# A change to a kernel

A Trainium2 kernel in Tile. Each change is traced through the code before it is run; then its result is given, and at the end why.

## The inputs

From the reference program:

~~~python
D_MODEL = 1024
BATCH = 1
SEQ = 2048
DEPTH = 2
DEC_BATCH = 1
DEC_SEQ = 32
PAST_LEN = 1024
CHUNK = 64
PLE_DIM = 256
D_BRANCH = D_MODEL // 2
CONV_A = 3
CONV_B = 31
C_HEADS = 4
C_CHUNK = 128
D_HEADS = 8
D_HEAD_DIM = D_BRANCH // D_HEADS
Q_BLOCK = 128
N_AB_LAYERS = (DEPTH + 1) // 2
N_CD_LAYERS = DEPTH // 2
AB_IN = 7 * D_BRANCH
CD_IN = 7 * D_BRANCH
EPS = 1e-6
kernel_name = 'hybrid_conv_sgmlp_stickbreak_stream_step'
_first_inputs = setup_inputs
_narrow_inputs = setup_inputs
~~~

The reference program's inputs, by name, type and shape:

~~~text
x_prompt: float32 [1, 2048, 1024]
x_sample: float32 [1, 32, 1024]
state_a_conv: float32 [1, 1, 2, 512]
state_b_conv: float32 [1, 1, 30, 512]
cache_d_k: float32 [1, 1, 1024, 8, 64]
cache_d_v: float32 [1, 1, 1024, 8, 64]
p_prompt: float32 [2, 1, 2048, 256]
p_sample: float32 [2, 1, 32, 256]
norm_g: float32 [2, 1024]
ple_gate: float32 [2, 1024, 1024]
ple_proj: float32 [2, 256, 1024]
ab_w_in: float32 [1, 1024, 3584]
a_conv_w: float32 [1, 3, 512]
b_conv_w: float32 [1, 31, 512]
b_ln_g: float32 [1, 512]
b_ln_b: float32 [1, 512]
ab_w_out: float32 [1, 1024, 1024]
cd_w_in: float32 [1, 1024, 3584]
c_ln_g: float32 [1, 512]
c_ln_b: float32 [1, 512]
c_ws: float32 [1, 4, 128, 128]
c_b: float32 [1, 4, 128]
cd_w_out: float32 [1, 1024, 1024]
final_g: float32 [1024]
~~~

## The kernel

This version passes the check below. Parts that the changes do not touch are left out, as marked.

~~~python
from collections import deque
from contextlib import ExitStack
import concourse.bass as bass
import concourse.tile as tile
from concourse import mybir
from concourse.masks import make_identity
F32 = mybir.dt.float32
F32R = mybir.dt.float32r
BF16 = mybir.dt.bfloat16
AF = mybir.ActivationFunctionType
ALU = mybir.AluOpType
PSUM = bass.MemoryType.PSUM
DRAM = bass.MemoryType.DRAM
P = 128
EPS = 1e-6
T = 2080
CW = (352, 352, 352, 352, 352, 320)
LC = (0, 352, 704, 0, 352, 704)
HC = ((0, 1, 2), (3, 4, 5))
HW_ = (1056, 1024)
HOFF = (0, 1056)
CMAX = 352
# ... lines 23 to 35 left out
K_NG, K_FG, K_CB, K_CA, K_BG, K_BB, K_CG, K_CBB = 0, 16, 24, 148, 160, 164, 168, 172
K_N = 176
# ... lines 38 to 56 left out
class Build:
    def __init__(self, tc, I, O):
        self.tc, self.nc, self.I, self.O = tc, tc.nc, I, O
        self.ready = set()
        self.lanes = []
        self.done_use = set()
        self.slots = {}
# ... lines 64 to 71 left out
    def need(self, *keys):
        n = 0
        for key in keys:
            while key not in self.ready:
                moved = bool(self.later)
                self.flush(True)
                moved |= self.pump()
                n += 1
                assert moved and n < 20000, f"nothing brings {key}"
    def drain(self, lane):
# ... lines 82 to 85 left out
    def lane(self, rate, *gens):
        l = Lane(rate)
        for g in gens:
            l.add(g)
        self.lanes.append(l)
        return l
# ... lines 92 to 102 left out
    def flush(self, all_=False):
        while self.later and (all_ or self.later[0][0] <= self.nstep):
            _, out, in_, key = self.later.popleft()
            self.nc.sync.dma_start(out, in_)
            if key is not None:
                self.ready.add(key)
    def split(self, hi, lo, src):
        self.nc.scalar.copy(hi, src)
        self.nc.vector.tensor_sub(lo, src, hi.bitcast(F32))
# ... lines 112 to 120 left out
    def tmp(self, tag, w, dt=F32, bufs=None):
        kw = {} if bufs is None else {"bufs": bufs}
        pool = self.tq if tag in ("sg", "zz") else self.tp
        t = pool.tile([P, CMAX], dt, tag=tag, name=tag, **kw)
        return t[:, :w]
    def plan(self, phases):
        steps, n = [], 0
        self.wsrc = []
        for ph, (half, srcs) in enumerate(phases):
# ... lines 130 to 139 left out
        for s, (ph, m, i, ci) in enumerate(steps):
            last[i] = s
            lastuse[(ph, ci)] = s
        self.steps = steps
        self.after = {}
# ... lines 145 to 149 left out
        self.wt, self.wf = {}, {}
# ... lines 151 to 154 left out
                t = self.wp.tile([P, 4, P], F32, tag="wf", name=f"wf{i}_{k}", bufs=2)
# ... lines 156 to 166 left out
    def run_phase(self, ph, epi, upto=99):
        nc = self.nc
        while self.steps and self.steps[0][0] == ph and self.steps[0][1] < upto:
            _, m, i, ci = self.steps.pop(0)
            self.need(("op", ph, ci))
            half = self.half_of[ph]
            c = HC[half][ci]
            w = CW[c]
            wt, x = self.wt[i], self.slots[(ph, ci)]
            self.pre(ph, m, c)
            ps = self.pm.tile([P, 512], F32, tag="mm", name="mm")[:, :w]
            n = 0
            for k in range(8):
                for a, b in ((0, 0), (0, 1), (1, 0)):
                    nc.tensor.matmul(ps, wt[:, a, k, :], x[:, b, k, :w], start=(n == 0), stop=(n == 23))
# ... lines 182 to 184 left out
            epi(m, c, w, ps)
            s = self.nstep
            self.nstep += 1
            for k in self.userel.get(s, ()):
                self.done_use.add(k)
                self.slots.pop(k)
            for i2 in self.after.get(s, ()):
                self.wconv(i2)
            self.flush()
            self.tick()
    def pre(self, ph, m, c):
        f = self.rowsrc.get(ph)
# ... lines 197 to 205 stand in the diff
        t = self.sp.tile([P, 2, 8, CMAX], F32R, tag="op", name=f"op{ph}_{ci}", bufs=3)
        self.slots[(ph, ci)] = t
        return t
    def prep_sbuf(self, ph, half, name):
        for ci in range(3):
            c = HC[half][ci]
            w = CW[c]
            while (ph - 1, ci) not in self.done_use:
                yield
            x = self.slot(ph, ci)
            for k in range(0, 8, 2):
                while (name, half, k, c) not in self.ready or (name, half, k + 1, c) not in self.ready:
                    yield
                src = self.R[:, k : k + 2, LC[c] : LC[c] + w]
                self.split(x[:, 0, k : k + 2, :w], x[:, 1, k : k + 2, :w], src)
                yield
            self.ready.add(("op", ph, ci))
    def prep_dram(self, ph, half, src, cond=None, norm=None):
        nc = self.nc
        pieces = [(ci, k) for ci in range(3) for k in range(0, 8, 2)]
        st = {}
# ... lines 227 to 269 stand in the diff
        self.rsqrt(out, ps, w)
    def start(self):
        nc, I = self.nc, self.I
        with ExitStack() as es:
            q = es.enter_context(self.tc.tile_pool(name="q0", bufs=1, reuse_waits="tile"))
            xl = {}
            def xload(c):
                t = q.tile([P, 8, CMAX], F32, tag="xs", name="xs", bufs=2)[:, :, : CW[c]]
                nc.sync.dma_start(t, I["x"][c][:, :, : CW[c]])
                xl[c] = t
            def stats():
                for c in range(6):
                    w = CW[c]
                    x = xl.pop(c)
# ... lines 284 to 290 stand in the diff
                        else:
                            nc.gpsimd.tensor_add(a, a, sq)
                        yield
                    nc.gpsimd.tensor_add(acc, a[:, 0], a[:, 1])
                    for _ in range(4):
                        yield
                    r = self.rp.tile([P, CMAX], F32, tag=f"r{c}", name=f"rstd0_{c}")[:, :w]
                    self.rstd[(0, c)] = r
                    self.rms(acc, r, w)
                    yield
                    if c < 3:
                        s = self.slot(0, c)
                        for k in range(0, 8, 2):
                            for d in range(2):
                                g = K_NG + k + d
                                nc.vector.scalar_tensor_tensor(
                                    out=x[:, k + d], in0=x[:, k + d], scalar=self.kc[:, g : g + 1], in1=r,
                                    op0=ALU.mult, op1=ALU.mult)
                            self.split(s[:, 0, k : k + 2, :w], s[:, 1, k : k + 2, :w], x[:, k : k + 2])
                            yield
                        self.ready.add(("op", 0, c))
                    if c + 2 < 6:
# ... lines 313 to 326 stand in the diff
                if n < len(seq):
                    l, c = seq[n]
                    f = q.tile([P, 2, CMAX], F32, tag="pf", name="pf", bufs=2)[:, :, : CW[c]]
                    nc.sync.dma_start(f, I["p"][l, c][:, :, : CW[c]])
                    pf[n] = f
            def pconv(n):
                if n < len(seq):
                    w = CW[seq[n][1]]
                    t = q.tile([P, 2, 2, CMAX], F32R, tag="pt", name="pt", bufs=2)
# ... lines 336 to 360 stand in the diff
                        self.tick()
                        if n == 8 and m == 0:
                            self.wload(0)
                        if n == 9 and m < 3:
                            self.wconv(m)
# ... lines 366 to 373 stand in the diff
        ph = 0 if half == 0 else 3
        q, R = self.l0p, self.R
        NP = 1024
        U, prod, sg = {}, {}, {}
        def segs(c, w, hist):
            lc = LC[c]
# ... lines 380 to 395 left out
        def pieces(hist):
# ... lines 397 to 399 left out
        def conv_b_dve(j):
            while ("u", j) not in self.ready:
                yield
            u = U[j]
            n = NP + 62 if half == 0 else NP
            acc = self.pacc.tile([P, 1536], F32, tag="acc", name="acc")
            wb = K_CB + 31 * j
            nc.vector.tensor_scalar(out=acc[:, :n], in0=u[:, 0:n], scalar1=self.kc[:, wb : wb + 1], scalar2=None, op0=ALU.mult)
            yield
            for t in range(1, 30):
                nc.vector.scalar_tensor_tensor(out=acc[:, :n], in0=u[:, t : t + n], scalar=self.kc[:, wb + t : wb + t + 1],
                                               in1=acc[:, :n], op0=ALU.mult, op1=ALU.add)
                yield
            for a, b, d in pieces(30):
                nc.vector.scalar_tensor_tensor(out=R[:, 4 + j, d : d + b - a], in0=u[:, 30 + a : 30 + b],
                                               scalar=self.kc[:, wb + 30 : wb + 31], in1=acc[:, a:b], op0=ALU.mult, op1=ALU.add)
            self.ready.add(("conv", j))
            yield
        def conv_b_pool(j):
            while ("u", j) not in self.ready:
                yield
            u = U[j]
            n = NP + 62 if half == 0 else NP
            wb = K_CB + 31 * j
            for a, b, d in pieces(30):
                nc.scalar.activation(R[:, 4 + j, d : d + b - a], u[:, a:b], AF.Copy, scale=self.kc[:, wb : wb + 1])
            yield
            for t in range(1, 31):
                f = q.tile([P, NP + 62], F32, tag="cv", name="cvt", bufs=2)
                nc.scalar.activation(f[:, :n], u[:, t : t + n], AF.Copy, scale=self.kc[:, wb + t : wb + t + 1])
                for a, b, d in pieces(30):
                    nc.gpsimd.tensor_add(R[:, 4 + j, d : d + b - a], R[:, 4 + j, d : d + b - a], f[:, a:b])
                yield
            self.ready.add(("conv", j))
            yield
        def conv_a(j):
# ... lines 436 to 438 left out
            f = q.tile([P, NP + 62], F32, tag="cv", name="cva", bufs=2)
            nc.vector.tensor_scalar(out=f[:, :n], in0=p[:, 0:n], scalar1=self.kc[:, wa : wa + 1], scalar2=None, op0=ALU.mult)
            nc.vector.scalar_tensor_tensor(out=f[:, :n], in0=p[:, 1 : 1 + n], scalar=self.kc[:, wa + 1 : wa + 2],
                                           in1=f[:, :n], op0=ALU.mult, op1=ALU.add)
# ... lines 443 to 452 stand in the diff
            for j in range(4):
                s = self.tmp("sg", w, bufs=self.nsg)
                nc.scalar.activation(s, v[:, j], AF.Sigmoid, bias=self.kc[:, K_BB + j : K_BB + j + 1], scale=self.kc[:, K_BG + j : K_BG + j + 1])
                nc.gpsimd.tensor_scalar(out=v[:, j], in0=v[:, j], scalar1=self.kc[:, K_BG + j : K_BG + j + 1],
                                        scalar2=self.kc[:, K_BB + j : K_BB + j + 1], op0=ALU.mult, op1=ALU.add)
                nc.gpsimd.tensor_mul(v[:, j], v[:, j], s)
                yield
            self.ready.add(("ln", half, c))
        def epi(m, c, w, ps):
            kind, j = AB_ORDER[m]
            col = LC[c]
            lastc = c == HC[half][2]
            if kind == "b_glu":
                s = self.tmp("sg", w, bufs=self.nsg)
                nc.scalar.activation(s, ps, AF.Sigmoid)
                sg[(j, c)] = s
            elif kind == "b_val":
                if j not in U:
                    U[j] = q.tile([P, NP + 92], F32, tag="u", name=f"u{j}", bufs=4)
                    init_row(U[j], j, 30, self.keep_b[:, j], I["sb"][:, j])
                s = sg.pop((j, c))
                for a, b, d in segs(c, w, 30):
                    nc.vector.tensor_mul(U[j][:, d : d + b - a], ps[:, a:b], s[:, a:b])
# ... lines 476 to 482 left out
            elif kind == "a_c":
                if j not in prod:
                    prod[j] = q.tile([P, NP + 36], F32, tag="prod", name=f"prod{j}", bufs=2)
                    init_row(prod[j], j, 2, self.keep_a[:, j], I["sa"][:, j])
                s = sg.pop((j, c))
                for a, b, d in segs(c, w, 2):
                    nc.vector.tensor_mul(prod[j][:, d : d + b - a], ps[:, a:b], s[:, a:b])
# ... lines 490 to 492 left out
            elif kind == "a_z":
                s = self.tmp("sg", w, bufs=self.nsg)
                nc.scalar.activation(s, ps, AF.Sigmoid)
                z = self.tmp("zz", w, bufs=2)
                nc.vector.tensor_mul(z, ps, s)
                nc.gpsimd.tensor_mul(R[:, j, col : col + w], R[:, j, col : col + w], z)
            elif kind == "a_b":
                nc.vector.tensor_mul(R[:, j, col : col + w], ps, R[:, j, col : col + w])
                self.ready.add(("cat", half, j, c))
            else:
                self.need(("ln", half, c))
                s = self.tmp("sg", w, bufs=self.nsg)
                nc.scalar.activation(s, ps, AF.Sigmoid)
                z = self.tmp("zz", w, bufs=2)
                nc.vector.tensor_mul(z, ps, s)
                nc.vector.tensor_mul(R[:, 4 + j, col : col + w], R[:, 4 + j, col : col + w], z)
                self.ready.add(("cat", half, 4 + j, c))
# ... lines 510 to 519 stand in the diff
        nc = self.nc
        def t(tag):
            return self.lp.tile([P, CMAX], F32, tag=tag, name=tag, bufs=2)[:, :w]
        a, b = t("l1"), t("l2")
# ... lines 524 to 529 stand in the diff
        nc.tensor.matmul(ps, self.on512, a, start=True, stop=True)
        for j in range(4):
            nc.vector.tensor_sub(v[:, j], v[:, j], ps)
        yield
        a = t("l1")
# ... lines 535 to 542 left out
        ps = self.stat_tile()[:, :w]
        nc.tensor.matmul(ps, self.on512, a, start=True, stop=True)
        r = t("l2")
        self.rsqrt(r, ps, w)
# ... lines 547 to 549 left out
    def out_proj(self, ph, half):
        nc, R = self.nc, self.R
        def epi(m, c, w, ps):
            col = LC[c]
            nc.vector.tensor_add(R[:, m, col : col + w], ps, self.rows.pop((ph, m, c)))
            self.ready.add(("h1", half, m, c))
        self.run_phase(ph, epi)
    def gate(self, ph, half, lay):
        nc, R = self.nc, self.R
        acc = {}
        def fin(c, w, a):
            for _ in range(2 if half == 1 and lay == 1 and c == 5 else 6):
                yield
            if lay == 0:
                r = self.rp.tile([P, CMAX], F32, tag=f"r{c}", name=f"rstd1_{c}")[:, :w]
                self.rstd[(1, c)] = r
                self.rms(a, r, w)
                self.ready.add(("rstd1", c))
                yield
                return
            r = a
# ... lines 571 to 577 stand in the diff
                        out=t[:, d], in0=R[:, k + d, LC[c] : LC[c] + w], scalar=self.kc[:, g : g + 1], in1=r,
                        op0=ALU.mult, op1=ALU.mult)
                o = HOFF[half] + LC[c]
                self.store(self.O["y"][:, k : k + 2, o : o + w], t, 0)
                yield
        def epi(m, c, w, ps):
            col = LC[c]
            row = R[:, m, col : col + w]
            s = self.tmp("sg", w, bufs=self.nsg)
            nc.scalar.activation(s, ps, AF.Sigmoid)
            nc.gpsimd.tensor_mul(s, s, self.rows.pop((ph, m, c)))
            nc.vector.tensor_add(row, row, s)
            if lay == 0:
                self.store(self.h2D[half][:, m, col : col + w], row, 1, ("h2", half, m, c))
            if c not in acc:
                acc[c] = self.tmp("acc", w, bufs=3)
                nc.scalar.activation(acc[c], row, AF.Square)
            else:
                t = self.tmp("zz", w, bufs=2)
                nc.scalar.activation(t, row, AF.Square)
                nc.gpsimd.tensor_add(acc[c], acc[c], t)
            if m == 7:
                self.lane(0.5, fin(c, w, acc[c]))
        self.run_phase(ph, epi)
    def l1_in(self, half, upto):
        nc, I, O = self.nc, self.I, self.O
        ph = 6 + half
        NP = 1024
        order = CD_ORDER[half]
        st = self.rows1
        hw = HW_[half]
        def finish_v(j, row):
            for b in range(2):
                at = self.pat.tile([P, 512], F32, tag="at", name="vt")
# ... lines 612 to 617 left out
                G = 2 * half + b
                self.store(self.vD[j][G], vs.bitcast(F32), 1, ("v", j, G))
                yield
            if half == 0:
                at = self.pat.tile([P, 512], F32, tag="at", name="vt")
# ... lines 623 to 626 left out
        def finish_kq(j, row, D, name):
            hi = None
            for l in range(2):
                t = self.dp.tile([P, NP], F32R, tag="hl", name="hl", bufs=2)
                if l == 0:
                    hi = t
# ... lines 633 to 638 left out
        def epi(m, c, w, ps):
# ... lines 640 to 642 left out
            if kind in ("d_v", "d_k", "d_q"):
                if (kind, j) not in st:
                    while len(self.fl.q) > 1:
                        self.fl.one()
                    st[(kind, j)] = self.dp.tile([P, hw], F32, tag="rw", name="rw", bufs=3)
                row = st[(kind, j)]
# ... lines 649 to 693 left out
    def ln_c(self, half, c):
# ... lines 695 to 700 left out
        for j in range(4):
            nc.scalar.activation(v[:, j], v[:, j], AF.Identity, bias=self.kc[:, K_CBB + j : K_CBB + j + 1],
                                 scale=self.kc[:, K_CG + j : K_CG + j + 1])
# ... lines 704 to 707 left out
    def mix(self, half):
# ... lines 709 to 713 left out
        for n, (b0, bn) in enumerate(blocks):
# ... lines 715 to 718 left out
            at = self.pat.tile([P, 512], F32, tag="at", name="ct")
# ... lines 720 to 725 left out
            at = self.pat.tile([P, 512], F32, tag="at", name="cm").rearrange("p (j t) -> p j t", j=4)
# ... lines 727 to 734 left out
    def sample(self):
        nc, I, q = self.nc, self.I, self.sap
        for g in range(2):
            kc, vc = {}, {}
            for j in (2 * g, 2 * g + 1):
                kc[j] = q.tile([P, 1024], F32, tag="kc", name="kc", bufs=2)
# ... lines 741 to 758 left out
            rev = keep[:, 1056::-1]
# ... lines 760 to 764 left out
            for b in range(0, 9, 4):
                at = self.pat.tile([P, 512], F32, tag="at", name="st")
# ... lines 767 to 787 left out
    def attention(self, groups):
# ... lines 789 to 791 left out
        kt, vt, qt, qn, carry = {}, {}, {}, {}, {}
# ... lines 793 to 799 left out
        def load(n):
            G, h, c = order[n]
            j, s = h // 2, h % 2
            kt[(G, h, c)] = t = q.tile([P, 512], F32R, tag="kt", name="kt", bufs=2)
            nc.sync.dma_start(t.bitcast(F32), self.kD[j][s, :, :, c * 512 : c * 512 + 512].rearrange("l d t -> (l d) t"))
            vt[(G, h, c)] = t = q.tile([P, 4, P], F32R, tag="vt", name="vt", bufs=4)
            nc.sync.dma_start(t.bitcast(F32), self.vD[j][c][:, :, s].rearrange("p b l d -> p b (l d)"))
        def loadq(G, h, p):
            j, s = h // 2, h % 2
            qn[(G, h, p)] = t = q.tile([P, 2, 256], F32R, tag="qt", name="qt", bufs=3)
            o = G * 512 + p * 256
# ... lines 811 to 845 stand in the diff
            off, parts = 0, []
            for kb in (2 * bank, 2 * bank + 1):
                o0 = off
                for i, bt in a:
                    if c == G and kb > i:
                        continue
                    nc.tensor.transpose(at[:, off : off + P], bt[:, kb * P : (kb + 1) * P], self.ident)
                    off += P
                parts.append((kb, o0, off - o0))
            t = q.tile([P, 2, 512], F32R, tag="aT", name="aT", bufs=3)
            self.split(t[:, 0, :off], t[:, 1, :off], at[:, :off])
            return t, parts
        pend = deque()
        def mul():
            n, bank, t, parts = pend.popleft()
            G, h, c, p = units[n]
            if (G, h) not in O:
                O[(G, h)] = self.po.tile([P, 512], F32, tag="o", name="o")
            o = O[(G, h)]
            final = c == 0 and bank == nbanks(n) - 1
            if final and p == 0:
                self.dzload(dz, G, h)
            for x, (kb, o0, w) in enumerate(parts):
                d = o[:, p * 256 + 256 - w : p * 256 + 256]
                for l in range(2):
                    nc.tensor.matmul(d, vt[(G, h, c)][:, kb], t[:, l, o0 : o0 + w],
                                     start=(c == G and p == 0 and bank == 0 and x == 0 and l == 0),
                                     stop=(final and p == 1 and x == 1 and l == 1))
            if final and p == 1:
                finish(n, O.pop((G, h)))
        def nbanks(n):
            G, h, c, p = units[n]
            return 2 if c < G else p + 1
# ... lines 879 to 888 left out
        A, O = {}, {}
        nu = len(units)
        for n in range(nu + 2):
            if n < nu:
                G, h, c, p = units[n]
                if n == 0:
                    while not all(k in self.ready for k in keys(*order[0])):
                        yield
                    loadq(G, h, 0)
                if n + 1 < nu and units[n + 1][0] == units[n + 1][2]:
                    x = units[n + 1]
                    while not all(k in self.ready for k in keys(*x[:3])):
                        yield
                    loadq(x[0], x[1], x[3])
                if p == 0:
                    want = min(n // 2 + 2, len(order))
                    while got < want:
                        ks = keys(*order[got])
                        if all(k in self.ready for k in ks):
                            load(got)
                            got += 1
                        elif got > n // 2:
                            break
# ... lines 912 to 935 stand in the diff
    def dzload(self, dz, G, h):
        j, s = h // 2, h % 2
        t = self.ap.tile([64, 512], F32, tag="dz", name="dz", bufs=1)
        self.nc.sync.dma_start(t, self.zD[j][64 * s : 64 * s + 64, G * 512 : G * 512 + 512])
        dz[(G, h)] = t
    def run(self):
        tc, nc, I = self.tc, self.nc, self.I
        es = ExitStack()
        def pool(name, side=None, space=None, stack=es):
            kw = {}
            if side is not None:
                kw["side"] = side
            if space is not None:
                kw["space"] = space
            return stack.enter_context(tc.tile_pool(name=name, bufs=1, reuse_waits="tile", **kw))
        with es:
            es.enter_context(tc.manual_schedule())
            dr = pool("dram", space=DRAM)
# ... lines 954 to 960 left out
            cp = pool("const")
            self.sp, self.wp, self.tp = pool("op"), pool("w"), pool("tmp")
            mst = ExitStack()
            self.pm = _Bufs((pool("pm", space=PSUM), 2), (pool("pmx", space=PSUM, side="right", stack=mst), 1))
            self.kc = cp.tile([P, K_N], F32, name="kc")
# ... lines 966 to 974 stand in the diff
            self.rstd, self.rows, self.rows1 = {}, {}, {}
            w0 = [I["win0"][m] for m in range(28)]
            ws = []
            for half in range(2):
                ws += [(half, w0), (half, [I["wout0"][m] for m in range(8)]), (half, [I["wg0"][m] for m in range(8)])]
            ix = {x: n for n, x in enumerate(CD_TILES)}
            for half in range(2):
                ws.append((half, [I["win1"][ix[x]] for x in CD_ORDER[half]]))
            for half in range(2):
                ws += [(half, [I["wout1"][m] for m in range(8)]), (half, [I["wg1"][m] for m in range(8)])]
            self.half_of = {n: x[0] for n, x in enumerate(ws)}
            self.plan(ws)
            for ci in range(3):
                self.done_use.add((-1, ci))
            def xrow(half):
                return lambda m, c: I["x"][c][:, m, : CW[c]]
            def drow(d):
# ... lines 992 to 1004 stand in the diff
                    ph = 3 * half
                    self.l0_in(half)
                    self.lane(1.0, self.prep_sbuf(ph + 2, half, "h1"))
                    self.out_proj(ph + 1, half)
                    if half == 0:
                        self.lane(1.0, self.prep_dram(
                            3, 1, lambda c, k: I["x"][c][:, k : k + 2, : CW[c]], norm=(K_NG, 0)))
# ... lines 1012 to 1021 stand in the diff
            self.idb, self.mk = self.l1c.tile([P, P], BF16, name="idb"), self.l1c.tile([P, P], BF16, name="mk")
            nc.vector.tensor_copy(self.idb, self.ident)
            nc.gpsimd.memset(self.mk, 0.0)
            nc.gpsimd.affine_select(out=self.mk, in_=self.mk, pattern=[[-1, P]], base=0, channel_multiplier=1,
                                    compare_op=ALU.is_gt, fill=-1e30)
            sst = ExitStack()
            self.l1c = pool("l1s", stack=sst)
# ... lines 1029 to 1037 left out
                nc.gpsimd.affine_select(out=s, in_=s, pattern=[[-1, 32]], base=0, channel_multiplier=1, compare_op=ALU.is_gt, fill=0.0)
            nc.gpsimd.tensor_scalar(out=self.sm1, in0=self.sm0, scalar1=-1.0, scalar2=1.0, op0=ALU.mult, op1=ALU.add)
            self.fl = Lane(0.5)
            self.dp = pool("dA", stack=dst)
            self.lane(1.0, self.prep_h2(7, 1))
# ... lines 1043 to 1048 stand in the diff
                                    compare_op=ALU.is_ge, fill=0.0)
            self.cb = self.cp.tile([P, 4, P], F32, name="cb")
            nc.sync.dma_start(self.cb, I["cb"])
            self.CV = self.cp.tile([P, 4, 1056], F32, name="CV")
            self.drain(self.fl)
            self.flush(True)
            dst.close()
            self.sap = pool("sample", stack=sst)
            sl = self.lane(0.25, self.sample())
            for c in HC[0]:
                self.lane(0.25, self.ln_c(0, c))
            self.lane(0.5, self.mix(0))
            self.l1_in(0, 99)
            self.drain(sl)
            self.flush(True)
            sst.close()
            for c in HC[1]:
                self.lane(0.25, self.ln_c(1, c))
            self.lane(0.5, self.mix(1))
            self.l1_in(1, 16)
            self.flush(True)
            cst.close()
            rst.close()
            self.pm.turn = self.pm.turn[:2]
            mst.close()
            self.po = _Bufs((self.po, 1), (pool("po2", space=PSUM), 1))
            dst = ExitStack()
# ... lines 1076 to 1082 stand in the diff
            self.drain(self.fl)
            self.flush(True)
            dst.close()
            rr = pool("R1")
            self.R = rr.tile([P, 8, 1056], F32, name="R1")
            at.rate = 2.4
            for half in range(2):
                ph = 8 + 2 * half
                self.lane(1.0, self.prep_sbuf(ph + 1, half, "h1"))
                self.out_proj(ph, half)
                if half == 0:
                    self.lane(1.0, self.prep_dram(10, 1, lambda c, k: self.catD[1][:, k : k + 2, LC[c] : LC[c] + CW[c]],
                                                  cond=lambda c, k: self.cat_ready(1, c, k)))
                self.gate(ph + 1, half, 1)
                if half == 0:
                    self.drain(at)
            while self.lanes:
                self.pump()
            self.flush(True)
            ast.close()
    def prep_h2(self, ph, half):
        return self.prep_dram(
            ph, half, lambda c, k: self.h2D[half][:, k : k + 2, LC[c] : LC[c] + CW[c]],
            cond=lambda c, k: ("rstd1", c) in self.ready and all(("h2", half, m, c) in self.ready for m in (k, k + 1)),
            norm=(K_NG + 8, 1))
    def cat_ready(self, half, c, k):
        if k < 4:
            return all(("cat", half, m, c) in self.ready for m in (k, k + 1))
        a, b = LC[c], LC[c] + (CW[c] if c != 2 else 320)
# ... lines 1112 to 1116 left out
class _Bufs:
    def __init__(self, *pools):
        self.turn = [(p, n) for p, n in pools for _ in range(n)]
        self.i = 0
    def tile(self, shape, dt, tag, name):
        p, n = self.turn[self.i % len(self.turn)]
        self.i += 1
        return p.tile(shape, dt, tag=tag, name=name, bufs=n)
def kernel(**inputs):
# ... lines 1126 to 1170 left out
    I = {k[3:]: nc.dram_tensor(k, v.shape, mybir.dt.from_np(v.dtype), kind="ExternalInput").ap() for k, v in ins.items()}
    O = {k: nc.dram_tensor(f"out_{k}", s, F32, kind="ExternalOutput").ap() for k, s in outs.items()}
# ... lines 1173 to 1179 left out
    kp, ks = rows(g["dk"].reshape(512, T))
# ... lines 1181 to 1188 left out
~~~

## The check

Each version is built for the chip and then run in the instruction-level simulator with its race detector on. The run must end, and the outputs must be finite and agree with the reference within bounds. A version can fail by a data race, a semaphore race, a deadlock, NaN or inf, wrong values, a read of memory that it has not written, or a refusal by the build. The simulator fills memory that was never written with NaN and refuses most reads of bytes that still belong to an earlier tile. Tile gives a tile its slot at its first write; tiles of one tag take their slots in the order in which the code first writes them, while other ready work may be reordered; a deadlock over slots is found when the kernel is built.

## Change 1, to the kernel above

~~~diff
--- before.py
+++ after.py
@@ -197,9 +197,9 @@
         if f is None:
             return
         cur = (ph, m, c)
-        for q in [cur] + [(s[0], s[1], HC[self.half_of[s[0]]][s[3]]) for s in self.steps[:2]]:
+        for q in [cur] + [(s[0], s[1], HC[self.half_of[s[0]]][s[3]]) for s in self.steps[:1]]:
             if q not in self.rows and self.rowsrc.get(q[0]) is not None:
-                t = self.tmp("row", CW[q[2]], bufs=3)
+                t = self.tmp("row", CW[q[2]], bufs=2)
                 self.nc.sync.dma_start(t, self.rowsrc[q[0]](q[1], q[2]))
                 self.rows[q] = t
     def slot(self, ph, ci):
@@ -227,43 +227,47 @@
         def load(n):
             ci, k = pieces[n]
             c = HC[half][ci]
-            t = self.tp.tile([P, 2, CMAX], F32, tag="stg", name="stg", bufs=2)[:, :, : CW[c]]
+            t = self.tp.tile([P, 2, CMAX], F32, tag="stg", name="stg", bufs=3)[:, :, : CW[c]]
             nc.sync.dma_start(t, src(c, k))
             st[n] = t
-        ahead = 0
+        def scale(n):
+            ci, k = pieces[n]
+            g, lay = norm
+            r = self.rstd[(lay, HC[half][ci])]
+            for q in range(2):
+                nc.vector.scalar_tensor_tensor(
+                    out=st[n][:, q], in0=st[n][:, q], scalar=self.kc[:, g + k + q : g + k + q + 1], in1=r,
+                    op0=ALU.mult, op1=ALU.mult)
+        loaded = scaled = 0
         for n, (ci, k) in enumerate(pieces):
-            c = HC[half][ci]
-            w = CW[c]
-            while ahead < min(n + 2, len(pieces)):
-                ac, ak = pieces[ahead]
-                if cond is not None and not cond(HC[half][ac], ak):
-                    if ahead > n:
-                        break
-                    yield
-                    continue
-                load(ahead)
-                ahead += 1
-            if k == 0:
-                while (ph - 1, ci) not in self.done_use:
-                    yield
-                x = self.slot(ph, ci)
-            else:
-                x = self.slots[(ph, ci)]
-            yield
-            t = st.pop(n)
-            if norm is not None:
-                g, lay = norm
-                r = self.rstd[(lay, c)]
-                for q in range(2):
-                    nc.vector.scalar_tensor_tensor(
-                        out=t[:, q], in0=t[:, q], scalar=self.kc[:, g + k + q : g + k + q + 1], in1=r,
-                        op0=ALU.mult, op1=ALU.mult)
-            self.split(x[:, 0, k : k + 2, :w], x[:, 1, k : k + 2, :w], t)
+            w = CW[HC[half][ci]]
+            while loaded <= n or scaled <= n or (k == 0 and (ph - 1, ci) not in self.done_use):
+                if loaded < min(n + 3, len(pieces)) and (cond is None or cond(HC[half][pieces[loaded][0]], pieces[loaded][1])):
+                    load(loaded)
+                    loaded += 1
+                elif scaled < min(n + 2, loaded):
+                    if norm is not None:
+                        scale(scaled)
+                    scaled += 1
+                yield
+            x = self.slot(ph, ci) if k == 0 else self.slots[(ph, ci)]
+            t = st[n]
+            hi, lo = x[:, 0, k : k + 2, :w], x[:, 1, k : k + 2, :w]
+            nc.scalar.copy(hi, t)
+            if scaled <= n + 1 < loaded:
+                if norm is not None:
+                    scale(n + 1)
+                scaled = n + 2
+            nc.vector.tensor_sub(lo, t, hi.bitcast(F32))
+            st.pop(n)
+            if loaded < min(n + 4, len(pieces)) and (cond is None or cond(HC[half][pieces[loaded][0]], pieces[loaded][1])):
+                load(loaded)
+                loaded += 1
             if k == 6:
                 self.ready.add(("op", ph, ci))
             yield
     def stat_tile(self):
-        return self.pstat.tile([P, 512], F32, tag=self.stat_tag, name="stat")
+        return self.pat.tile([P, 512], F32, tag="at", name="stat")
     def rms(self, acc, out, w):
         ps = self.stat_tile()[:, :w]
         self.nc.tensor.matmul(ps, self.on1024, acc, start=True, stop=True)
@@ -284,7 +288,7 @@
                     acc = self.tmp("acc", w, bufs=3)
                     a = None
                     for k in range(0, 8, 2):
-                        sq = q.tile([P, 2, CMAX], F32, tag="sq", name="sq", bufs=3)[:, :, :w]
+                        sq = q.tile([P, 2, CMAX], F32, tag="sq", name="sq", bufs=2)[:, :, :w]
                         nc.scalar.activation(sq, x[:, k : k + 2], AF.Square)
                         if a is None:
                             a = sq
@@ -313,14 +317,12 @@
                         xload(c + 2)
                     yield
             pw = {}
-            def pweights(l):
-                t = q.tile([P, 2, 2, 1024], F32R, tag="pw", name="pw", bufs=1)
-                for k in range(2):
-                    for d in (0, 512):
-                        f = self.wp.tile([P, 4, P], F32, tag="wf", name="pwf", bufs=2).rearrange("p a b -> p (a b)")
-                        nc.sync.dma_start(f, I["wple"][l][:, k, d : d + 512])
-                        self.split(t[:, 0, k, d : d + 512], t[:, 1, k, d : d + 512], f)
-                pw[l] = t
+            def pweights(l, d):
+                t = q.tile([P, 2, 2, 512], F32R, tag="pw", name="pw", bufs=3)
+                f = q.tile([P, 2, 512], F32, tag="pwf", name="pwf", bufs=2)
+                nc.sync.dma_start(f, I["wple"][l][:, :, d : d + 512])
+                self.split(t[:, 0], t[:, 1], f)
+                pw[(l, d)] = t
             pf, pt = {}, {}
             seq = [(l, c) for l in range(2) for c in range(6)]
             def pload(n):
@@ -336,25 +338,27 @@
                     self.split(t[:, 0, :, :w], t[:, 1, :, :w], pf.pop(n))
                     pt[n] = t
             pload(0)
-            pweights(0)
+            pweights(0, 0)
             pconv(0)
+            pweights(0, 512)
             xload(0)
             pload(1)
             xload(1)
-            lane = self.lane(0.5, stats())
+            lane = self.lane(1.0, stats())
             for n, (l, c) in enumerate(seq):
                 w = CW[c]
-                t, wl = pt.pop(n), pw[l]
+                t = pt.pop(n)
                 pload(n + 2)
                 for mg in range(4):
-                    row = q.tile([P, 2, CMAX], F32, tag="prow", name="prow", bufs=3)[:, :, :w]
+                    row = q.tile([P, 2, CMAX], F32, tag="prow", name="prow", bufs=2)[:, :, :w]
                     for m4 in range(2):
                         m = mg * 2 + m4
                         ps = self.pm.tile([P, 512], F32, tag="mm", name="mm")[:, :w]
                         j = 0
                         for k in range(2):
+                            wl = pw[(l, 512 * (m // 4))]
                             for a, b in ((0, 0), (0, 1), (1, 0)):
-                                nc.tensor.matmul(ps, wl[:, a, k, m * P : (m + 1) * P], t[:, b, k, :w],
+                                nc.tensor.matmul(ps, wl[:, a, k, (m % 4) * P : (m % 4 + 1) * P], t[:, b, k, :w],
                                                  start=(j == 0), stop=(j == 5))
                                 j += 1
                         nc.scalar.copy(row[:, m4], ps)
@@ -366,8 +370,10 @@
                     nc.sync.dma_start(self.plD[l][c // 3][:, mg * 2 : mg * 2 + 2, LC[c] : LC[c] + w], row)
                     if mg == 0:
                         pconv(n + 1)
+                if n == 4:
+                    pweights(1, 0)
                 if n == 5:
-                    pweights(1)
+                    pweights(1, 512)
             self.drain(lane)
     def l0_in(self, half):
         nc, I, O = self.nc, self.I, self.O
@@ -443,10 +449,12 @@
             for a, b, d in pieces(2):
                 nc.vector.scalar_tensor_tensor(out=R[:, j, d : d + b - a], in0=p[:, 2 + a : 2 + b],
                                                scalar=self.kc[:, wa + 2 : wa + 3], in1=f[:, a:b], op0=ALU.mult, op1=ALU.add)
-        def ln_b(c):
+        def ln_b(c, wait):
             for j in range(4):
                 while ("conv", j) not in self.ready:
                     yield
+            for _ in range(wait):
+                yield
             w = CW[c]
             v = R[:, 4:8, LC[c] : LC[c] + w]
             yield from self.layernorm(v, w)
@@ -510,10 +518,10 @@
         for j in range(4):
             self.ready.discard(("u", j))
             self.ready.discard(("conv", j))
-        self.lane(0.6, *(conv_b_dve(j) for j in (1, 2, 3)))
-        self.lane(0.4, conv_b_pool(0))
+        self.lane(0.5, *(conv_b_dve(j) for j in (1, 3)))
+        self.lane(0.4, *(conv_b_pool(j) for j in (0, 2)))
         for c in HC[half]:
-            self.lane(0.25, ln_b(c))
+            self.lane(0.25, ln_b(c, 3 * (c % 3)))
         self.lane(1.0, self.prep_sbuf(ph + 1, half, "cat"))
         self.run_phase(ph, epi)
     def layernorm(self, v, w):
@@ -524,6 +532,7 @@
         nc.gpsimd.tensor_add(a, v[:, 0], v[:, 1])
         nc.gpsimd.tensor_add(b, v[:, 2], v[:, 3])
         nc.gpsimd.tensor_add(a, a, b)
+        yield
         yield
         yield
         ps = self.stat_tile()[:, :w]
@@ -571,7 +580,7 @@
             self.rms(a, r, w)
             yield
             for k in range(0, 8, 2):
-                t = self.tp.tile([P, 2, CMAX], F32, tag="stg", name="yt", bufs=2)[:, :, :w]
+                t = self.tp.tile([P, 2, CMAX], F32, tag="stg", name="yt", bufs=3)[:, :, :w]
                 for d in range(2):
                     g = K_FG + k + d
                     nc.vector.scalar_tensor_tensor(
@@ -811,35 +820,31 @@
             for l in range(2):
                 for d in range(2):
                     nc.sync.dma_start(t[64 * d : 64 * d + 64, l].bitcast(F32), self.qD[j][s, l, :, o : o + 256])
-        def scores(n):
+        def scores(n, e):
             G, h, c, p = units[n]
-            res = []
+            if c == G and e == 0:
+                qt[p] = qn.pop((G, h, p))
+            i = 2 * p + e
+            N = 512 if c < G else P * (i + 1)
+            z = self.pz.tile([P, 512], F32, tag="z", name="z")
+            qq, kk = qt[p], kt[(G, h, c)]
+            nc.tensor.matmul(z[:, :N], qq[:, 0, e * P : e * P + P], kk[:, :N], start=True, stop=False)
+            nc.tensor.matmul(z[:, :N], qq[:, 1, e * P : e * P + P], kk[:, :N], start=False, stop=(c < G))
             if c == G:
-                qt[p] = qn.pop((G, h, p))
-            for i in (2 * p, 2 * p + 1):
-                N = 512 if c < G else P * (i + 1)
-                z = self.pz.tile([P, 512], F32, tag="z", name="z")
-                qq, kk, iq = qt[p], kt[(G, h, c)], (i % 2) * P
-                nc.tensor.matmul(z[:, :N], qq[:, 0, iq : iq + P], kk[:, :N], start=True, stop=False)
-                nc.tensor.matmul(z[:, :N], qq[:, 1, iq : iq + P], kk[:, :N], start=False, stop=(c < G))
-                if c == G:
-                    nc.tensor.matmul(z[:, N - P : N], self.idb, self.mk, start=False, stop=True)
-                kp = q.tile([P, 513], F32, tag="kp", name="kp", bufs=4)
-                nc.gpsimd.memset(kp[:, N : N + 1], 1.0)
-                bt = q.tile([P, 512], F32, tag="bt", name="bt", bufs=6)
-                res.append((i, N, z, kp, bt))
-            for i, N, z, kp, bt in res:
-                nc.scalar.activation(kp[:, :N], z[:, :N], AF.Sigmoid, scale=-0.125)
-            for i, N, z, kp, bt in res:
-                nc.scalar.activation(bt[:, :N], z[:, :N], AF.Sigmoid, scale=0.125)
-                rev = kp[:, N::-1]
-                init = 1.0 if c == G else carry[i]
-                nc.vector.tensor_tensor_scan(rev, rev, z[:, 0:1].to_broadcast([P, N + 1]), init, op0=ALU.mult, op1=ALU.bypass)
-                if c > 0:
-                    carry[i] = q.tile([P, 1], F32, tag=f"cr{i}", name="cr", bufs=2)
-                    nc.vector.tensor_copy(carry[i], kp[:, 0:1])
-                nc.gpsimd.tensor_mul(bt[:, :N], bt[:, :N], kp[:, 1 : N + 1])
-            return [(i, bt) for i, N, z, kp, bt in res]
+                nc.tensor.matmul(z[:, N - P : N], self.idb, self.mk, start=False, stop=True)
+            kp = q.tile([P, 513], F32, tag="kp", name="kp", bufs=4)
+            nc.gpsimd.memset(kp[:, N : N + 1], 1.0)
+            bt = q.tile([P, 512], F32, tag="bt", name="bt", bufs=6)
+            nc.scalar.activation(kp[:, :N], z[:, :N], AF.Sigmoid, scale=-0.125)
+            nc.scalar.activation(bt[:, :N], z[:, :N], AF.Sigmoid, scale=0.125)
+            rev = kp[:, N::-1]
+            init = 1.0 if c == G else carry[i]
+            nc.vector.tensor_tensor_scan(rev, rev, z[:, 0:1].to_broadcast([P, N + 1]), init, op0=ALU.mult, op1=ALU.bypass)
+            if c > 0:
+                carry[i] = q.tile([P, 1], F32, tag=f"cr{i}", name="cr", bufs=2)
+                nc.vector.tensor_copy(carry[i], kp[:, 0:1])
+            nc.gpsimd.tensor_mul(bt[:, :N], bt[:, :N], kp[:, 1 : N + 1])
+            return i, bt
         def turn(n, bank, a):
             G, h, c, p = units[n]
             at = self.pat.tile([P, 512], F32, tag="at", name="at")
@@ -912,24 +917,16 @@
                         else:
                             yield
             m = n - 2
-            if m >= 0:
-                pend.append((m, 0) + turn(m, 0, A[m]))
-                yield
-            if n < nu:
-                if len(pend) > 2:
-                    mul()
-                A[n] = scores(n)
-                yield
-            if m >= 0 and nbanks(m) == 2:
+            for e in range(2):
+                if n < nu:
+                    A.setdefault(n, []).append(scores(n, e))
+                if m >= 0 and e < nbanks(m):
+                    pend.append((m, e) + turn(m, e, A[m]))
+                yield
                 while len(pend) > 2:
                     mul()
-                pend.append((m, 1) + turn(m, 1, A[m]))
-                yield
-                while len(pend) > 2:
-                    mul()
-                yield
-            if m >= 0:
-                A.pop(m)
+                yield
+            A.pop(m, None)
         while pend:
             mul()
             yield
@@ -966,9 +963,8 @@
             nc.sync.dma_start(self.kc, I["kc"])
             self.ident = cp.tile([P, P], F32, name="ident")
             make_identity(nc, self.ident)
-            self.on1024, self.on512 = cp.tile([P, P], F32, name="on1024"), cp.tile([P, P], F32, name="on512")
+            self.on1024 = cp.tile([P, P], F32, name="on1024")
             nc.gpsimd.memset(self.on1024, 1.0 / 1024)
-            nc.gpsimd.memset(self.on512, 1.0 / 512)
             self.eps = cp.tile([P, 1], F32, name="eps")
             nc.gpsimd.memset(self.eps, EPS)
             self.keep_b, self.keep_a = cp.tile([P, 4, 30], F32, name="keep_b"), cp.tile([P, 4, 2], F32, name="keep_a")
@@ -992,13 +988,15 @@
                 return lambda m, c: d[:, m, LC[c] : LC[c] + CW[c]]
             self.rowsrc = {1: xrow(0), 4: xrow(1), 2: drow(self.plD[0][0]), 5: drow(self.plD[0][1]),
                            8: drow(self.h2D[0]), 10: drow(self.h2D[1]), 9: drow(self.plD[1][0]), 11: drow(self.plD[1][1])}
+            self.pat = _Bufs((pool("pat", space=PSUM), 2))
             rst = ExitStack()
             self.rp = pool("rstd", side="right", stack=rst)
             with ExitStack() as l0:
-                self.pacc, self.pstat = pool("pacc", space=PSUM, stack=l0), _Bufs((pool("pst", space=PSUM, stack=l0), 2))
-                self.stat_tag = "st"
+                self.pacc = pool("pacc", space=PSUM, stack=l0)
                 self.start()
                 self.l0p, self.lp = pool("l0", stack=l0), pool("ln0", stack=l0)
+                self.on512 = self.lp.tile([P, P], F32, name="on512")
+                nc.gpsimd.memset(self.on512, 1.0 / 512)
                 self.R = self.l0p.tile([P, 8, 1056], F32, name="R0")
                 self.tq, self.nsg = self.l0p, 4
                 for half in range(2):
@@ -1012,10 +1010,7 @@
                     else:
                         self.lane(1.0, self.prep_h2(6, 0))
                     self.gate(ph + 2, half, 0)
-                self.need(("rstd1", 5))
-            self.pz, self.pat = _Bufs((pool("pz", space=PSUM), 2)), _Bufs((pool("pat", space=PSUM), 2))
-            self.po = pool("po", space=PSUM)
-            self.pstat, self.stat_tag = self.pat, "at"
+            self.pz, self.po = _Bufs((pool("pz", space=PSUM), 2)), pool("po", space=PSUM)
             dst = ExitStack()
             self.l1c = pool("l1c")
             self.tq, self.nsg = self.l1c, 2
@@ -1043,6 +1038,8 @@
             self.l1_in(0, 12)
             cst = ExitStack()
             self.cp, self.lp = pool("c", side="right", stack=cst), pool("ln1", side="right", stack=cst)
+            self.on512 = self.lp.tile([P, P], F32, name="on512")
+            nc.gpsimd.memset(self.on512, 1.0 / 512)
             self.wT = self.cp.tile([P, 4, P], F32, name="wT")
             nc.sync.dma_start(self.wT, I["wT"])
             nc.gpsimd.affine_select(out=self.wT, in_=self.wT, pattern=[[0, 4], [1, P]], base=0, channel_multiplier=-1,
@@ -1076,7 +1073,7 @@
             self.dp = pool("dB", stack=dst)
             ast = ExitStack()
             self.ap = pool("attn", side="right", stack=ast)
-            at = self.lane(1.5, self.attention((0, 1)), self.attention((2, 3)))
+            at = self.lane(1.5, self.attention((0, 1, 2, 3)))
             self.lane(1.0, self.prep_dram(8, 0, lambda c, k: self.catD[0][:, k : k + 2, LC[c] : LC[c] + CW[c]],
                                           cond=lambda c, k: self.cat_ready(0, c, k)))
             self.l1_in(1, 99)
~~~

### Trace

**1. Hunks, in order.**
- `pre`: lookahead `self.steps[:1]`; tag `row` 3 to 2.
- `prep_dram`: `stg` 2 to 3 slots, up to three pieces loaded, scale of piece n+1 hoisted.
- `stat_tile`: PSUM from `self.pat`, tag `at`; `pstat` is gone.
- `stats`: `sq` 3 to 2. `pweights`: half-width `pw` with 3 slots, new `pwf`. `prow` 3 to 2. Stats lane 1.0.
- `ln_b` gains `wait`; conv rows split (1,3) and (0,2); `layernorm` gains a yield.
- `yt`: 3 slots.
- `scores(n, e)`: one z per call; the attention loop is interleaved.
- `on512` moves into `lp`, twice. `pat` opens early. `need(("rstd1", 5))` goes. The two attention generators merge.

**2. `row`, two slots.** First step: current and next are loaded, two live. At step s, row s is present and s+1 is loaded; its slot is that of s-1, whose reader in `epi` (`self.rows.pop`) was issued in the step before. On the last step of phase 1 the next step belongs to phase 2, still one row ahead. At the end of phase 2, `rowsrc.get(3)` is None. At most two are live; closed by `self.steps[:1]`.

**3. `prep_dram` by hand.** n=0: `loaded < min(0+3, 12)` loads 0, 1, 2, and `scaled < min(n+2, loaded)` scales 0 and 1. The loop leaves with scaled=2. `scaled <= n + 1 < loaded` is 2 <= 1, false, so piece 1 is not scaled twice. After `st.pop(0)`, `loaded < min(4, 12)` loads piece 3 into a slot whose readers (copy and tensor_sub) precede it. Live: 1, 2, 3.
n=1: scaled=2, so 2 <= 2 < 4 scales piece 2 and sets 3. n=11: loaded=12 and 12 <= 12 < 12 is false. Each piece is scaled once, before its copy. `rstd[(1, c)]` exists because the `cond` of `prep_h2` asks for `("rstd1", c)` before the load; layer 0's come from `start`, which ends in `drain(lane)`.

**4. Can `stg` be exhausted across lanes?** A second user arriving while three tiles are held would wait on reads issued behind it. `prep_h2(7, 1)` follows `prep_h2(6, 0)`, and the removed `need` no longer separates them. With `("rstd1", 3)` behind six yields at rate 0.5 plus `rms`, about 14 ticks pass if a tick advances a lane by its rate. Lane 6 now takes about one yield per piece, and its last load (piece 11, after piece 8) comes once piece 8's own `done_use` has passed. Phase 7's first load is gated by `("rstd1", c) in self.ready`, and its lane is created only after `gate(5)` has returned, so it comes later.

The other pair is `yt` in `gate(9)` against `prep_dram(10, 1)`. Here the k=4 pieces are gated by `cat_ready`, so pieces 0 and 1 are consumed after `done_use`, while `fin` still counts its yields. A window with three live tiles and a `yt` exists only for some lane timings. The old loop also held two tiles of two at some yields. The Lane class is left out, so this stays a possibility without a shown schedule.

**5. Removed `need`: what outlives `l0`?** It also called `flush(True)`. The pending `fin` for layer 0 reads `acc` from `tp`, writes `rp`, and takes PSUM from `pat`; none belongs to `l0`. The stores of `row` read `R0` in `l0p`, with delay 1. `run_phase` increments `nstep` and then calls `self.flush()`, which issues entries due at or below `nstep`; the store made in the last `epi` is due at that value if its delay counts from `nstep`. The body of `store` is left out. No unflushed read of `R0` is shown.

**6. PSUM banks.** Layer 0: pm 2, pmx 1, pat 2, pacc 1536 fp32 = 3 banks, total 8. After `l0` closes: 3 + 2 + pz 2 + po 1 = 8. After `mst.close()`: 2+2+2+1, plus po2, 8. Each stat tile is filled and read before the next yield in `layernorm`, and `_Bufs.tile` accepts the arguments used.

**7. `start`.** `sq`: the k=0 tile stays live as `a`; k=2, 4, 6 use the other slot in turn, each freed by its `tensor_add`. The old three slots would have jammed at k=6 under strict rotation, so slots come from those free.
`pw`: (0,0), (0,512), then (1,0) after n=4 fill three. (1,512) after n=5 takes the slot of a layer-0 tile, whose last matmul is in n=5. Index `(m % 4 + 1) * P` reaches 512, matching the width, and `512 * (m // 4)` selects the key. `pwf` and `t[:, 0]` are both [P, 2, 512]; the DMA writes `pwf` before the split.

**8. Space.** q0: xs 22528, sq 5632, pf 5632, pt 11264, pw 24576, pwf 8192, prow 5632; 83456 bytes, opened before `l0p`. The layer-0 pools show R0 33792, u 17856, prod 8480, cv 8688, sg 5632, zz 2816, ln0 5632+512: 83408, formerly 82896 without `on512`. tmp gains 1408, const loses 512. The layer-0 total thus grows by about 1.4 KiB. Weight buffers and other tags are left out, so the total cannot be formed; this stays open but small.

**9. Convolutions and layernorm.** `conv_b_pool` for rows 0 and 2 writes and reads each `cvt` in one step, so two `cv` slots shared with `cva` suffice. The Pool add reads only SBUF, which is legal. Row j is written by one generator, and `ln_b` waits for all four `("conv", j)`. `on512` is memset in `ln0` before `l0_in` and again in `ln1` before `ln_c`.

**10. Attention.** `bt`, six slots: at trip n, A[n-2] and A[n-1] give four; `scores(n,0)` and `scores(n,1)` make six. The next trip's first `bt` reuses a tile of n-2, whose turns were issued in trip n. With `nbanks` = 1, bank 0 covers kb 0 and 1, all of p=0.
`aT`, three slots: at each turn pend holds at most two, then `mul` reduces it. `vt`: at even n pend holds only unit n-3, order n//2-2; the load at n//2+1 makes four live. Last trips: `n < nu` stops scores; in the first two trips `A.pop(m, None)` handles negative m.
z is released within its own `scores`; start and stop flags are unchanged. `qn.pop` runs only at e=0.

**11. Merged generator.** Waiting for G=2 keys leaves two units of G=1 unfinished, so half 0's cat arrives later. The keys come from phase 7, whose operands come from `prep_h2(7, 1)`, not from attention. No cycle; `drain(at)` still ends it.

**12. Weighing.** No certain fault was found. The open risks are a build refusal for space (step 8) and a `stg` slot deadlock in a narrow lane timing (step 4). The riskiest new access is the third prefetch into `stg`, closed within its lane by `st.pop(n)` preceding the load under `loaded < min(n + 4, len(pieces))`. The forecast is a pass.

Verdict before the run: it passes the check (chance of passing: 70 in 100).

### Result

The version deadlocked.

~~~text
DeadlockException: Deadlock detected!
Tile yt_26961 (needed by I-26962, InstTensorScalarPtr from kernel.py::586) is waiting for a slot of tag 'stg' of pool 'tmp' (bufs=3); all of that tag's slots are held by stg_26887, stg_26897, stg_26907.
Tile mm_27081 (needed by I-27082, InstMatmult from kernel.py::181) is waiting for a slot of tag 'mm' (without tag= or offset=, a tile's tag is its name) of pool 'pm' (bufs=2); all of that tag's slots are held by mm_26994, mm_27036.
If the tiles on a line above must be live at the same time, raise bufs= for their tag or give some of them another tag.
  line 1170, in kernel: with tile.TileContext(nc) as tc:
~~~

## Trying a fix

Step 4 names this pair: `yt_26961` needs tag `stg`, while `stg_26887`, `stg_26897` and `stg_26907`, likely of phase 10, hold its three slots; `mm_27081` likely waits behind. `min(n + 4, len(pieces))` leaves three live at every steady yield. Phase 10 must leave `yt` one slot.

~~~diff
--- before.py
+++ after.py
@@ -239,9 +239,10 @@
                     out=st[n][:, q], in0=st[n][:, q], scalar=self.kc[:, g + k + q : g + k + q + 1], in1=r,
                     op0=ALU.mult, op1=ALU.mult)
+        depth = 2 if ph == 10 else 3
         loaded = scaled = 0
         for n, (ci, k) in enumerate(pieces):
             w = CW[HC[half][ci]]
             while loaded <= n or scaled <= n or (k == 0 and (ph - 1, ci) not in self.done_use):
-                if loaded < min(n + 3, len(pieces)) and (cond is None or cond(HC[half][pieces[loaded][0]], pieces[loaded][1])):
+                if loaded < min(n + depth, len(pieces)) and (cond is None or cond(HC[half][pieces[loaded][0]], pieces[loaded][1])):
                     load(loaded)
                     loaded += 1
@@ -261,5 +262,5 @@
             nc.vector.tensor_sub(lo, t, hi.bitcast(F32))
             st.pop(n)
-            if loaded < min(n + 4, len(pieces)) and (cond is None or cond(HC[half][pieces[loaded][0]], pieces[loaded][1])):
+            if loaded < min(n + 1 + depth, len(pieces)) and (cond is None or cond(HC[half][pieces[loaded][0]], pieces[loaded][1])):
                 load(loaded)
                 loaded += 1
@@ -588,5 +589,5 @@
                         op0=ALU.mult, op1=ALU.mult)
                 o = HOFF[half] + LC[c]
-                self.store(self.O["y"][:, k : k + 2, o : o + w], t, 0)
+                nc.sync.dma_start(self.O["y"][:, k : k + 2, o : o + w], t)
                 yield
         def epi(m, c, w, ps):
~~~

Phase 10 now holds at most two `stg` tiles at any yield, so one of three slots stays free for `yt`. Its store is issued directly, so even `fin` lanes advancing together need only that slot. Other phases keep three pieces, and no tile is added. Remaining risks are a wrong reading of the holders and a fault later in the build or in the simulator that the deadlock hid; a pass is likely. Chance of passing: 80 in 100.

The patched version passed the check.

The run confirms that the cycle over `stg` is gone; the patched version was not run on a chip. The patch cures the fault, giving up the third prefetched piece in phase 10. "at every steady yield" holds only where `cond` passes. The message names no phase, but the holders bear the name `stg`, which in the printed code only `prep_dram` gives, and in the printed `run` only the lane of phase 10 can still load pieces once a `yt` is written. No other printed place needs mending.

## Why change 1 failed

The deciding rule comes from the check's stated slot rule: a tile takes its slot at its first write, so when all slots of its tag are held, at least one must be freed by reads that do not stand behind that write. Here `nc.vector.tensor_sub(lo, t, hi.bitcast(F32))` is written after the `yt` write, on the same engine, and `tc.manual_schedule()` keeps that engine in the written order. Before the change two slots were shared in the same way; likely lane timing kept `yt` away from full moments.

On a chip. The build stops while the instructions are being ordered, so no program exists and nothing reaches a chip.

The trace in hindsight. Step 4 reached the right pair, "`yt` in `gate(9)` against `prep_dram(10, 1)`", then left it as "a possibility without a shown schedule". Step 12 closed the access only "within its lane", although the danger came from another lane.

What went unchecked was how often three are held. Step 3's own count, "Live: 1, 2, 3", already showed that a mid-run yield leaves no free slot when `cond` passes. The old loop held one tile at its last yield and two at its middle one. So the comparison "The old loop also held two tiles of two at some yields" hid a real change: while `cond` passes, the free moments had disappeared from the third load until the final pieces. The merged attention lane may also move the time at which `cat_ready` passes, which step 11 weighed only for a cycle of keys.

Two smaller steps were also inexact, without effect on the result. Step 3's "The loop leaves with scaled=2" holds only while `done_use` is still awaited. If `done_use` already holds, the loop leaves with scaled=1, and the hoisted `scale(n + 1)` scales piece 1, still only once. Step 11's "two units" is an undercount: the wait before `loadq(x[0], x[1], x[3])` stands ahead of `scores(n, e)`, so units n-2 and n-1 have not passed `turn` and unit n is not yet scored.

The byte sums of step 8 recount correctly, and the patched version adds no tile to them.

To carry over. When a prefetch is deepened on a tag that another lane also writes, count the free slots at every yield; if the prefetch holds all of them there, a first write by the other lane can stand ahead of the reads that would free one.
